# A change to a kernel

A Trainium2 kernel in raw Bass. Each change is traced through the code before it is run; then its result is given, and at the end why.

## The inputs

From the reference program:

~~~python
D_MODEL = 1024
BATCH = 1
SEQ = 512
DEPTH = 2
GRID_W = 64
CTX_LEN = 256
N_MIXERS = 4
KIND_POOL = 0
KIND_CONV = 1
KIND_MLA = 2
KIND_DIFF = 3
ATTN_KINDS = (KIND_MLA, KIND_DIFF)
Q_BLOCK = 128
ROPE_BASE = 10000.0
NORM_EPS = 1e-6
D_FF = 4 * D_MODEL
POOL_WINDOWS = (2, 4, 8, 16)
POOL_GROUP = D_MODEL // len(POOL_WINDOWS)
CONV_WIDTH = 3
MLA_HEADS = D_MODEL // 128
MLA_NOPE = 128
MLA_ROPE = 64
MLA_V = 128
MLA_Q_LORA = 3 * D_MODEL // 8
MLA_KV_LORA = D_MODEL // 4
MLA_SCALE = (MLA_NOPE + MLA_ROPE) ** -0.5
DIFF_HEADS = D_MODEL // 128
DIFF_HEAD_DIM = D_MODEL // (2 * DIFF_HEADS)
DIFF_SCALE = DIFF_HEAD_DIM ** -0.5
kernel_name = "hybrid_interleaved_diffusion_trunk"
_drawn_inputs = setup_inputs
def setup_inputs(seed: int = 0) -> dict:
    key = jax.random.key(seed)
    k = jax.random.split(key, 24)
    def nrm(i, shape, scale):
        return jax.random.normal(k[i], shape, jnp.float32) * scale
    n_pool = len(range(KIND_POOL, DEPTH, N_MIXERS))
    n_conv = len(range(KIND_CONV, DEPTH, N_MIXERS))
    n_mla = len(range(KIND_MLA, DEPTH, N_MIXERS))
    n_diff = len(range(KIND_DIFF, DEPTH, N_MIXERS))
    D = D_MODEL
    return dict(
        x=nrm(0, (BATCH, SEQ, D), 1.0),
        c=nrm(1, (BATCH, D), 1.0),
        ctx=nrm(2, (BATCH, CTX_LEN, D), 1.0),
        c_ctx=nrm(3, (D,), 1.0),
        ada_w=nrm(4, (DEPTH, D, 6 * D), 0.5 * D ** -0.5),
        ada_b=nrm(5, (DEPTH, 6 * D), 0.02),
        norm_g=1.0 + nrm(6, (DEPTH, 4, D), 0.05),
        ffn_w1=nrm(7, (DEPTH, D, D_FF), D ** -0.5),
        ffn_w2=nrm(8, (DEPTH, D_FF, D), D_FF ** -0.5),
        pool_w=nrm(9, (n_pool, len(POOL_WINDOWS), POOL_GROUP, POOL_GROUP), POOL_GROUP ** -0.5),
        pool_scale=1.0 + nrm(10, (n_pool, D), 0.1),
        conv_in_w=nrm(11, (n_conv, D, 3 * D), D ** -0.5),
        conv_w=nrm(12, (n_conv, CONV_WIDTH, D), CONV_WIDTH ** -0.5),
        conv_out_w=nrm(13, (n_conv, D, D), D ** -0.5),
        mla_w_down=nrm(14, (n_mla, D, MLA_Q_LORA + MLA_KV_LORA + MLA_ROPE), D ** -0.5),
        mla_g_q=1.0 + nrm(15, (n_mla, MLA_Q_LORA), 0.05),
        mla_g_kv=1.0 + nrm(16, (n_mla, MLA_KV_LORA), 0.05),
        mla_w_uq=nrm(17, (n_mla, MLA_Q_LORA, MLA_HEADS * (MLA_NOPE + MLA_ROPE)), MLA_Q_LORA ** -0.5),
        mla_w_ukv=nrm(18, (n_mla, MLA_KV_LORA, MLA_HEADS * (MLA_NOPE + MLA_V)), MLA_KV_LORA ** -0.5),
        mla_w_o=nrm(19, (n_mla, MLA_HEADS * MLA_V, D), (MLA_HEADS * MLA_V) ** -0.5),
        diff_w_qkv=nrm(20, (n_diff, D, 3 * D), D ** -0.5),
        diff_lambda=nrm(21, (n_diff, 4, DIFF_HEAD_DIM), 0.1),
        diff_g_subln=1.0 + nrm(22, (n_diff, 2 * DIFF_HEAD_DIM), 0.05),
        diff_w_o=nrm(23, (n_diff, D, D), D ** -0.5),
    )
def setup_inputs(seed=0):
    import zlib
    import numpy as np
    out = dict(_drawn_inputs(seed))
    spreads = {}
    factors = {}
    for name, (base, spread) in spreads.items():
        noise = np.random.default_rng([zlib.crc32(name.encode()), seed]).standard_normal(out[name].shape)
        drawn = base * np.exp(spread * noise) if base else spread * noise
        out[name] = __import__('jax').numpy.asarray(drawn.astype(out[name].dtype))
    for name, factor in factors.items():
        out[name] = (out[name] * factor).astype(out[name].dtype)
    return out
~~~

## The kernel

This version passes the check below. Parts that the changes do not touch are left out, as marked.

~~~python
from contextlib import ExitStack
import concourse.bass as bass
from concourse import mybir
F32 = mybir.dt.float32
F32R = mybir.dt.float32r
ALU = mybir.AluOpType
ACT = mybir.ActivationFunctionType
P = 128
D = 1024
NC = D // P
T = 512
NT = T // P
H = D // 2
Q = D // 4
FF = 4096
# ... lines 16 to 22 stand in the diff
Q_UNITS = 8
POOL_U = 0
FFN_U = (1, 1 + 4 * Q_UNITS + 16)
CONV_U = 1 + 4 * Q_UNITS
OUT_U = CONV_U + 12
UNITS = FFN_U[1] + 4 * Q_UNITS
RAW_SLOTS, W_SLOTS = 2, 3
# ... lines 30 to 35 left out
SHIFT_M, SCALE_M, GATE_M, SHIFT_F, SCALE_F, GATE_F = range(6)
# ... lines 37 to 40 left out
LATER_SEGS = ((0, GATE_F), (1, SCALE_M), (1, SHIFT_M), (1, GATE_M), (1, SCALE_F), (1, SHIFT_F), (1, GATE_F))
ADA_SLOTS = 3
LATER_AT = [4 + i for i in range(24)] + [28, 28, 29, 29, 30, 30, 35, 35] + [36 + i // 2 for i in range(16)] + [52 + i for i in range(8)]
ROW_AT_UNIT = [LATER_AT[NC * s + NC - 1] + 1 for s in range(len(LATER_SEGS))]
ROW_AT = {LATER_AT[NC * s + NC - 1] + 1: s for s in range(len(LATER_SEGS))}
V_SHIFT, V_SCALE, V_FSHIFT, V_FSCALE, V_G, V_FG, V_CONV, V_END = 0, 8, 16, 24, 32, 40, 48, 72
# ... lines 47 to 51 left out
def trunk(nc, x, c, ada_w, ada_b, norm_g, ffn_w1, ffn_w2, pool_w, pool_scale, conv_in_w, conv_w, conv_out_w, out):
    with ExitStack() as ctx:
        def sb(name, shape, dt=F32, stack=ctx):
            return stack.enter_context(nc.sbuf_tensor(name, shape, dt))
        def sem(name):
            return ctx.enter_context(nc.semaphore(name))
        xs = sb("xs", [P, NT, D])
        y = sb("y", [P, NT * D])
        in_hi = sb("in_hi", [P, NC, T], F32R)
        in_lo = sb("in_lo", [P, NC, T], F32R)
        with ExitStack() as early:
            xn_tok = sb("xn_tok", [P, NT * D], F32, early)
            win = sb("win", [P, NC, T], F32, early)
        mid_hi = sb("mid_hi", [P, NC, T], F32R)
        mid_lo = sb("mid_lo", [P, NC, T], F32R)
# ... lines 67 to 74 stand in the diff
        w_hi, w_lo = w_parts[:, :, 0, :], w_parts[:, :, 1, :]
        ada_raw = sb("ada_raw", [P, ADA_SLOTS, D])
        ada_sum = sb("ada_sum", [P, 2, D])
        mod_rows = sb("mod_rows", [P, 2, D])
# ... lines 79 to 85 stand in the diff
        c_col = sb("c_col", [P, NC])
        mod = sb("mod", [P, 7, NC])
        silu_t = sb("silu_t", [P, 4, NC])
        st = sb("st", [P, 4, NT, 8])
        st0 = sb("st0", [P, 9, NT])
        st_y = sb("st_y", [P, NT, 4])
        ident = sb("ident", [P, P])
        ones = sb("ones", [P, P])
        picks = sb("picks", [P, P])
        eps = sb("eps", [P, 1])
        ps = ctx.enter_context(nc.psum_tensor("ps", [P, 8, T], F32))
        rows_dram = nc.dram_tensor("rows_dram", (len(LATER_SEGS), D), F32, kind="Internal").ap()
        y_feat = y[:, :].rearrange("p (n t) -> p n t", n=NC)
        y_tok = y[:, :].rearrange("p (j d) -> p j d", j=NT)
        g_row = ada_raw[:, 2, :]
        xn_in = xn_fm[:, :, PAD:PAD + T]
        xn = xn_tok[:, :].rearrange("p (j d) -> p j d", j=NT)
        xt = xn_tok[:, :].rearrange("p (n t) -> p n t", n=NC)
        a_row, sh_row = mod_rows[:, 0, :], mod_rows[:, 1, :]
        vec_rows = work[0:V_END, 0, 0:P]
        ada_rows_sb, silu_wide = cu, cu[:, 0, Q:2 * Q].rearrange("p (k m) -> p k m", k=NC)
        junk = work
        A, SH, A_BY_W, TMP, A_F, SH_F, TMP_F = (mod[:, i, :] for i in range(7))
        c_in, vec_in, row_in, out_done = sem("c_in"), sem("vec_in"), sem("row_in"), sem("out_done")
        x_in = [sem(f"x_in{j}") for j in range(NT)]
        raw_in = [sem(f"raw_in{s}") for s in range(RAW_SLOTS)]
        pre_in = [sem(f"pre_in{s}") for s in range(6)]
        ada_in = [sem(f"ada_in{s}") for s in range(ADA_SLOTS)]
# ... lines 114 to 129 stand in the diff
        ada_used, sum_zero, row_summed, row_made, row_out = sem("ada_used"), sem("sum_zero"), sem("row_summed"), sem("row_made"), sem("row_out")
        gate_in, a_in, sh_in = sem("gate_in"), sem("a_in"), sem("sh_in")
        w_hi_ready, w_lo_ready, unit_done, bank_done = sem("w_hi_ready"), sem("w_lo_ready"), sem("unit_done"), sem("bank_done")
        relu_done, hid_hi, hid_sq, hid_lo = sem("relu_done"), sem("hid_hi"), sem("hid_sq"), sem("hid_lo")
        y_sum, y_sq, y_eps, y_rms, y_rcp = sem("y_sum"), sem("y_sq"), sem("y_eps"), sem("y_rms"), sem("y_rcp")
        v_ready, x_new, x_sq, x_rms, x_rcp = sem("v_ready"), sem("x_new"), sem("x_sq"), sem("x_rms"), sem("x_rcp")
        h_scaled, h_full, h_turned, h_hi, h_lo = sem("h_scaled"), sem("h_full"), sem("h_turned"), sem("h_hi"), sem("h_lo")
        c_copied, cu_ready, cu_pad = sem("c_copied"), sem("cu_ready"), sem("cu_pad")
        z_mid, z_left, z_ready = sem("z_mid"), sem("z_left"), sem("z_ready")
        gated, g_hi, g_lo = sem("gated"), sem("g_hi"), sem("g_lo")
        block = ctx.enter_context(nc.Block())
        def raw_value(u):
            n = 0
            for v in range(u % RAW_SLOTS, u + 1, RAW_SLOTS):
                n += 32 if CONV_U <= v < OUT_U and (v - CONV_U) // 2 in CV_GROUPS else 16
            return n
# ... lines 146 to 162 left out
        def quarter(n):
            return slice(n * Q, (n + 1) * Q)
        def pool_banks(g):
            at = 0 if g % 2 == 0 else 4
            return ps[:, at:at + 2, :].rearrange("p a (t n) -> p (a t) n", n=Q)
# ... lines 168 to 202 left out
        def y_half(b, t, h):
            if b == 2:
                return bank(LAST_PAIRS[2][h], t)
            return y_tok[:, t, half(h)]
# ... lines 207 to 212 left out
        FIRST_COPIED = ((0, 2), (0, 3), (1, 2), (1, 3))
        FIRST_MADE = ((0, 0), (1, 0), (0, 1), (1, 1), 2, 3)
        FIRST_BANK = {(0, 0): 6, (1, 0): 6, (0, 1): 6, (0, 2): 7, (0, 3): 7, (1, 2): 7, (1, 3): 7, (1, 1): 7}
        def first_part(side, pair):
# ... lines 217 to 233 stand in the diff
                    sp.wait_ge(ada_done, before[-1] + 1)
                seg, part = PRE[i]
                sp.dma_start(pre_slot(i), ada_rows(0)[:, :, seg * D + part * Q:seg * D + (part + 1) * Q]).then_inc(pre_in[PRE_SLOTS[i]], 16)
            def load_ada(i):
                if i < ADA_SLOTS:
                    sp.wait_ge(ada_done, len(PRE))
                else:
                    sp.wait_ge(ada_used, i - ADA_SLOTS + 1)
                layer, seg = LATER_SEGS[i // NC]
                sp.dma_start(ada_raw[:, i % ADA_SLOTS, :], ada_rows(layer)[:, i % NC, seg * D:(seg + 1) * D]).then_inc(ada_in[i % ADA_SLOTS], 16)
            def load(u):
                if u == 1:
                    sp.wait_ge(ada_done, 1 + max(i for i in range(PRE_F) if PRE_SLOTS[i] == 0))
                elif u > 1:
                    sp.wait_ge(w_lo_ready, u - 1)
                done = raw_in[u % RAW_SLOTS]
# ... lines 250 to 252 left out
                elif CONV_U <= u < OUT_U:
                    g, kk = (u - CONV_U) // 2, (u - CONV_U) % 2
# ... lines 255 to 263 left out
                elif OUT_U <= u < FFN_U[1]:
                    g, kk = (u - OUT_U) // 2, (u - OUT_U) % 2
                    sp.dma_start(raw_cols(u), w_rows(conv_out_w[0, kk * UK * P:(kk + 1) * UK * P, g * UN:(g + 1) * UN])).then_inc(done, 16)
                else:
                    layer = 0 if u < CONV_U else 1
                    q, j = (u - FFN_U[layer]) // Q_UNITS, (u - FFN_U[layer]) % Q_UNITS
                    if layer == 0 and q == 0 and j < 4:
                        kk, n = j // 2, j % 2
                    else:
                        kk, n = j % 2, j // 2
                    if j < 4:
                        src = ffn_w1[layer, kk * UK * P:(kk + 1) * UK * P, q * QF + n * UN:q * QF + (n + 1) * UN]
                    else:
                        src = ffn_w2[layer, q * QF + kk * UK * P:q * QF + (kk + 1) * UK * P, (n - 2) * UN:(n - 1) * UN]
# ... lines 278 to 303 left out
        def _(pe):
# ... lines 305 to 321 left out
            def sum_row(u, p, free):
# ... lines 323 to 325 left out
                for j in range(4):
                    mm = nc.tensor.matmul(bank(p + 1, 3)[32 * j:32 * (j + 1), 0:Q], ones[:, 0:32], ada_sum[:, s % 2, quarter(j)],
# ... lines 328 to 348 left out
            def first_pair(b, u, p, cols=COLS):
                for side in (0, 1):
                    tokens = toks(2 * side, 2)
# ... lines 352 to 386 left out
            def turn_tokens(b, t):
# ... lines 388 to 394 left out
                at = turn_bank(b, t)
# ... lines 396 to 457 left out
            def add_up(i):
                pe.wait_ge(pre_in[PRE_SLOTS[i]], pre_value(i))
                if i >= 2:
                    if PRE[i - 2][0] == GATE_M:
                        pe.wait_ge(gate_sums, i - 2 - PRE_GATE + 1)
                    else:
                        pe.wait_ge(cols_read, cols_value(i - 2))
                if PRE[i][0] == GATE_M:
                    pe.wait_ge(row_in, 16 * 3)
                    nc.tensor.matmul(ps[0:32, pre_bank(i), 0:Q], ones[0:1, 0:32], gate_row[0:1, quarter(PRE[i][1])], start=True, stop=False)
                for k in range(NC):
                    j = k % 4
                    mm = nc.tensor.matmul(ps[32 * j:32 * (j + 1), pre_bank(i), 0:Q], silu_wide[:, k, :], pre_slot(i)[:, k, :],
                                          start=k < 4 and not (PRE[i][0] == GATE_M and j == 0), stop=k >= 4)
                mm.then_inc(ada_done, 1)
            def turn_up(i):
                row = ada_rows_sb[:, i % 2, 0:Q]
                if PRE[i][0] == GATE_M:
                    part = PRE[i][1]
                    pe.wait_ge(gate_sums, part + 1)
                    if part >= 2:
                        pe.wait_ge(y0_gated, part - 1)
                    mm = nc.tensor.matmul(ps[:, 6 + part % 2, 0:Q], picks[:, :], row, start=True, stop=True)
                else:
                    pe.wait_ge(ada_row, cols_value(i))
                    for e in range(2):
                        mm = nc.tensor.matmul(ps[:, pre_bank(i), Q + e:Q + e + 1], row[:, e * P:(e + 1) * P], picks[:, 0:1], start=True, stop=True)
                mm.then_inc(ada_turned, 1)
            def spread(row):
                for e in range(2):
                    mm = nc.tensor.matmul(ps[:, e, :], ones[0:1, :], row[0:1, half(e)], start=True, stop=True)
                mm.then_inc(row_spread, 1)
            def turn_x(j):
                pe.wait_ge(xn_ready, j + 1)
                if j >= 2:
                    pe.wait_ge(xn_copied, j - 1)
                at = 4 + 2 * (j % 2)
# ... lines 495 to 500 stand in the diff
                    pe.wait_ge(y0_copied, g - 1)
                for t in range(NT):
                    for kk in range(2):
                        n = 2 * g + kk
                        mm = three(pool_banks(g)[:, t, :], in_hi[:, n, toks(t)], in_lo[:, n, toks(t)],
                                   w_hi[:, 0, n * Q:(n + 1) * Q], w_lo[:, 0, n * Q:(n + 1) * Q], kk == 0, kk == 1)
                mm.then_inc(pool_done, 1)
            def turn_first(side, pair):
                pe.wait_ge(x1_norm, 2 * side + 2)
                pe.wait_ge(y0_gated, GROUPS)
# ... lines 511 to 513 left out
                elif pair == 1:
# ... lines 515 to 522 left out
            def start_pairs():
# ... lines 524 to 563 left out
                turn_up(PRE_F + 5)
                add_up(PRE_F + 6)
                second_unit(3)
                turn_up(PRE_F + 6)
                add_up(PRE_F + 7)
                turn_up(PRE_F + 7)
# ... lines 570 to 574 left out
                second_unit(1).then_inc(unit_done, 1)
                need_weights(4)
                for m in range(4):
# ... lines 578 to 606 stand in the diff
                turn_up(i)
            ffn(0)
            def conv_free(g, m):
# ... lines 610 to 622 left out
            last_pairs(2, OUT_U, lambda h, t: conv_free(6 + h, t), lambda k: pe.wait_ge(g_lo, k + 1))
            ffn(1)
        @block.scalar
# ... lines 626 to 634 stand in the diff
                p = FFN_P[layer] + q * 4 + k
                for m in range(4):
                    n = 4 * k + m
# ... lines 638 to 642 left out
                    nc.scalar.activation(mid_hi[:, n, :], work[:, n % 2, :], ACT.Square).then_inc(hid_hi, 1)
# ... lines 644 to 667 left out
            def tokens_hi(b, t):
                act.wait_ge(h_turned, tile_value(b, t))
                at = turn_bank(b, t)
                nc.scalar.activation(in_hi[:, :, toks(t)], ps[:, at:at + 2, :].rearrange("p a (n q) -> p (a n) q", q=P), ACT.Copy).then_inc(h_hi, 1)
            def boundary(b):
# ... lines 673 to 683 left out
                split_hi(u + 1)
# ... lines 685 to 687 left out
                split_hi(u + 2)
            def ffn(layer):
                u0 = FFN_U[layer]
                for q in range(QUARTERS):
                    for j in range(Q_UNITS):
                        u = u0 + q * Q_UNITS + j
                        if q == QUARTERS - 1 and j >= 6:
                            break
                        if u > u0:
# ... lines 697 to 704 stand in the diff
                         (norm_g[0, 0:1, :].rearrange("l (r p) -> (l r) p", p=P), NC),
                         (norm_g[0, 2:3, :].rearrange("l (r p) -> (l r) p", p=P), NC),
# ... lines 707 to 713 stand in the diff
            for j in range(NT):
                act.wait_ge(x_in[j], 16)
                nc.scalar.activation(win[:, 2 * j:2 * j + 2, :], xs[:, j, :].rearrange("p (a n) -> p a n", a=2), ACT.Square, accum_out=st0[:, 0, j:j + 1]).then_inc(x0_sq, 1)
                act.wait_ge(x0_sq, j + 1)
                nc.scalar.activation(st0[:, 1, j:j + 1], st0[:, 0, j:j + 1], ACT.Sqrt, bias=eps[:, 0:1], scale=1.0 / D).then_inc(x0_rms, 1)
            act.wait_ge(vec_turned, 1)
            nc.scalar.activation(vec[:, :], ps[:, ADA_BANK, 0:V_END], ACT.Copy).then_inc(vec_ready, 1)
            for j in range(NT):
                act.wait_ge(xn_turned, j + 1)
                at = 4 + 2 * (j % 2)
                nc.scalar.activation(xn_in[:, :, toks(j)], ps[:, at:at + 2, :].rearrange("p a (n q) -> p (a n) q", q=P), ACT.Copy).then_inc(xn_copied, 1)
            def copy_sums(i):
                act.wait_ge(ada_done, i + 1)
                if i >= 2:
                    act.wait_ge(ada_turned, i - 1)
                nc.scalar.activation(ada_rows_sb[:, i % 2, 0:Q], ps[:, pre_bank(i), 0:Q], ACT.Copy).then_inc(ada_row, 1)
            def pool_input(n):
                g = n // 2
                act.wait_ge(mod_step, g + 1)
# ... lines 733 to 751 stand in the diff
                wait_pos(act, x1_sq, t)
                nc.scalar.activation(junk[:, :, :], xs[:, t, :].rearrange("p (a n) -> p a n", a=2), ACT.Square, accum_out=st0[:, 5, t:t + 1]).then_inc(x1_sq, 1)
                act.wait_ge(x1_sq, t + 1)
                nc.scalar.activation(st0[:, 6, t:t + 1], st0[:, 5, t:t + 1], ACT.Sqrt, bias=eps[:, 0:1], scale=1.0 / D).then_inc(x1_rms, 1)
            def copy_first(side, pair):
                act.wait_ge(x1_turned, FIRST_TURNED.index((side, pair)) + 1)
                nc.scalar.activation(xt[first_part(side, pair)], first_turn(side, pair), ACT.Copy).then_inc(xt_copied, 1)
            def first_hi(i):
                act.wait_ge(f_made, i + 1)
                part = first_part(*FIRST_MADE[i]) if i < 4 else (slice(None), slice(2 * FIRST_MADE[i], 2 * FIRST_MADE[i] + 2))
# ... lines 762 to 786 stand in the diff
            pool_input(7)
            diff_hi(6)
            diff_hi(7)
# ... lines 790 to 792 left out
            nc.scalar.activation(st0[:, 3, :], st0[:, 2, :], ACT.Sqrt, bias=eps[:, 0:1], scale=1.0 / D).then_inc(y0_rms, 1)
            split_hi(1)
            first_root(0)
            copy_sums(PRE_F)
            first_root(1)
            copy_sums(PRE_F + 1)
# ... lines 799 to 845 left out
        def _(dve):
# ... lines 847 to 903 left out
            def tokens_lo(b, t):
                dve.wait_ge(h_hi, tile_value(b, t))
                at = turn_bank(b, t)
# ... lines 907 to 933 left out
            def finish_row(s):
                _, seg = LATER_SEGS[s]
                dve.wait_ge(row_summed, s + 1)
                wait_pos(dve, row_out, 16 * s)
                src = bank((ROW_AT_UNIT[s] - 1) // 2 + 1, 3)[:, 0:Q]
# ... lines 939 to 967 left out
            nc.vector.tensor_scalar(silu_t[:, 1, :], silu_t[:, 0, :], 1.0, None, ALU.add).then_inc(silu_step, 1)
            dve.wait_ge(silu_step, 1)
            nc.vector.reciprocal(silu_t[:, 2, :], silu_t[:, 1, :]).then_inc(silu_step, 1)
            dve.wait_ge(silu_step, 2)
# ... lines 972 to 977 stand in the diff
                dve.wait_ge(x0_rcp, j + 1)
                nc.vector.tensor_scalar(xn[:, j, :], xs[:, j, :], st0[:, 8, j:j + 1], None, ALU.mult).then_inc(xn_ready, 1)
# ... lines 980 to 987 stand in the diff
            norm_x(2)
            for i in (2, 3):
# ... lines 990 to 1001 stand in the diff
                late = seg in (SHIFT_F, SCALE_F)
                new = ps[:, pre_bank(i), Q:Q + 2]
                dve.wait_ge(ada_turned, i + 1)
                dve.wait_ge(vec_ready, 1)
                if seg in (SHIFT_M, SHIFT_F):
                    at = (V_FSHIFT if late else V_SHIFT) + 2 * part
                    nc.vector.tensor_tensor((SH_F if late else SH)[:, n], new, vec[:, at:at + 2], ALU.add).then_inc(cols_read, 1)
                    return
                tmp, a = (TMP_F, A_F) if late else (TMP, A)
                at = (V_FSCALE if late else V_SCALE) + 2 * part
                nc.vector.tensor_tensor(tmp[:, n], new, vec[:, at:at + 2], ALU.add).then_inc(cols_read, 1)
                dve.wait_ge(cols_read, cols_value(i))
                at = (V_FG if late else V_G) + 2 * part
                nc.vector.scalar_tensor_tensor(out=a[:, n], in0=tmp[:, n], scalar=1.0, in1=vec[:, at:at + 2],
                                               op0=ALU.add, op1=ALU.mult).then_inc(mod_step, 1)
                if not late:
                    dve.wait_ge(mod_step, part + 1)
                    nc.vector.tensor_scalar(A_BY_W[:, n], A[:, n], 1.0 / WINDOWS[part], None, ALU.mult).then_inc(scale_ready, 1)
# ... lines 1020 to 1030 stand in the diff
                nc.vector.scalar_tensor_tensor(out=in_lo[:, n, :], in0=win[:, n, :], scalar=SH[:, n:n + 1], in1=in_hi[:, n, :].bitcast(F32),
                                               op0=ALU.add, op1=ALU.subtract).then_inc(d_lo, 1)
            def gate_copy(part):
                i = PRE_GATE + part
# ... lines 1035 to 1044 stand in the diff
                dve.wait_ge(y0_gated, GROUPS)
                nc.vector.scalar_tensor_tensor(out=xs[:, t, :], in0=y_tok[:, t, :], scalar=st0[:, 4, t:t + 1], in1=xs[:, t, :],
                                               op0=ALU.mult, op1=ALU.add).then_inc(x1_new, 1)
            def first_norm(t):
# ... lines 1049 to 1051 left out
                nc.vector.tensor_scalar(y_tok[:, t, :], xs[:, t, :], st0[:, 7, t:t + 1], None, ALU.mult).then_inc(x1_norm, 1)
            def first_input(i):
# ... lines 1054 to 1057 left out
                else:
                    pair, part = FIRST_MADE[i], slice(0, T)
# ... lines 1060 to 1062 left out
                for e in range(2):
                    n = 2 * pair + e
                    src = first_turn(side, pair)[:, e, :] if i < 4 else xt[:, n, part]
                    op = nc.vector.tensor_scalar(xt[:, n, part], src, A_F[:, n:n + 1], SH_F[:, n:n + 1], ALU.mult, ALU.add)
                op.then_inc(f_made, 1)
            def first_lo(i):
# ... lines 1069 to 1110 stand in the diff
            nc.vector.tensor_tensor(st_y[:, :, 0:2], st_y[:, :, 0:2], st_y[:, :, 2:4], ALU.add).then_inc(y0_sum, 1)
            dve.wait_ge(y0_sum, 1)
            nc.vector.tensor_tensor(st0[:, 2, :], st_y[:, :, 0], st_y[:, :, 1], ALU.add).then_inc(y0_sum, 1)
            group_gate(3)
# ... lines 1115 to 1118 left out
            columns(PRE_F)
# ... lines 1120 to 1122 left out
            columns(PRE_F + 1)
# ... lines 1124 to 1150 left out
            for g in range(6):
# ... lines 1152 to 1166 left out
                else:
                    for m in range(4):
# ... lines 1169 to 1171 left out
                        nc.vector.tensor_tensor(y_feat[:, n, :], y_feat[:, n, :], bank(CONV_P + g, m), ALU.mult).then_inc(gated, 1)
# ... lines 1173 to 1178 left out
            for t in range(NT):
                finish_y(3, t)
                y_recip(3, t)
                for h in range(2):
                    nc.vector.scalar_tensor_tensor(out=xs[:, t, half(h)], in0=y_tok[:, t, half(h)], scalar=stat(3, t, 4), in1=xs[:, t, half(h)],
# ... lines 1184 to 1227 stand in the diff
                nc.gpsimd.memset(ada_sum[:, s % 2, :], 0.0).then_inc(sum_zero, 1)
                zeroed[0] += 1
                pool.wait_ge(sum_zero, zeroed[0])
                pool.dma_start(ada_sum[0:1, s % 2, :], ada_b[layer:layer + 1, seg * D:(seg + 1) * D]).then_inc(bias_in[s % 2], 16)
            def next_g(layer, n):
                for j in range(4):
                    pool.dma_start(g_four[32 * j:32 * (j + 1), :], norm_g[layer, n:n + 1, quarter(j)].to_broadcast([32, Q])).then_inc(g_in, 16)
# ... lines 1235 to 1239 left out
            nc.gpsimd.memset(cu[:, :, T + 1:T + 2], 0.0).then_inc(cu_pad, 1)
# ... lines 1241 to 1282 left out
~~~

## The check

Each version is built for the chip and then run in the instruction-level simulator with its race detector on. The run must end, and the outputs must be finite and agree with the reference within bounds. A version can fail by a data race, a semaphore race, a deadlock, NaN or inf, wrong values, a read of memory that it has not written, or a refusal by the build. The simulator fills memory that was never written with NaN and refuses most reads of bytes that still belong to an earlier tile. The race detector takes semaphore waits and drains, with what follows from them, as order. Queue order serves between TensorE's matmuls and transposes, except in the row-tile case below; on another engine it does not order a compute instruction's write after an earlier compute instruction's read, whatever the distance. It also counts as data races, when nothing orders them, two engines on one PSUM bank and 32-partition quadrant, reads included; two matmuls from different row tiles of one tiling mode into one bank and quadrant; and two Pool instructions in which different Q7 cores both read or both write the same 16 partitions, the cores being counted from each operand's start partition. A wait on an engine's compute instruction covers its earlier compute instructions. Most reads of SBUF or PSUM bytes last written under another tensor's name are refused, padding included.

## Change 1, to the kernel above

~~~diff
--- before.py
+++ after.py
@@ -16,7 +16,10 @@
 EPS = 1e-6
 WINDOWS = (2, 4, 8, 16)
 GROUPS = len(WINDOWS)
-PAD = WINDOWS[-1] // 2
+BAND_GROUP = 2
+BAND_CHUNK = 2 * BAND_GROUP
+BAND = P - 1 + WINDOWS[-1]
+PAD = WINDOWS[BAND_GROUP - 1] // 2
 UK, UN = 4, 512
 QUARTERS = 4
 QF = FF // QUARTERS
@@ -67,8 +70,10 @@
         raw = sb("raw", [P, RAW_SLOTS, UK * UN])
         with ExitStack() as early:
             sb("pool_unit", [P, 2 * UK * UN], F32, early)
-            sb("unused", [P, 2 * W_SLOTS * UK * UN - 2 * UK * UN - (4 + NC) * (T + 2 * PAD) - D], F32, early)
-            sums = [sb(f"sums{i}", [P, 2, T + 2 * PAD], F32, early) for i in range(2)]
+            sb("unused", [P, 2 * W_SLOTS * UK * UN - 2 * UK * UN - (2 + NC) * (T + 2 * PAD) - D - 6 * BAND - T], F32, early)
+            zero = sb("zero", [P, T], F32R, early)
+            bands = sb("bands", [P, 3, GROUPS - BAND_GROUP, BAND], F32, early)
+            pairs = sb("pairs", [P, 2, T + 2 * PAD], F32, early)
             pool_row = sb("pool_row", [P, D], F32, early)
             xn_fm = sb("xn_fm", [P, NC, T + 2 * PAD], F32, early)
         w_parts = sb("w_parts", [P, W_SLOTS, 2, UK * UN], F32R)
@@ -79,7 +84,6 @@
         gate_row = sb("gate_row", [P, D])
         fin = sb("fin", [P, Q])
         g_four = sb("g_four", [P, Q])
-        edge = sb("edge", [P, 2 * sum(WINDOWS)])
         work = sb("work", [P, 2, T])
         cu = sb("cu", [P, 2, T + 2])
         vec = sb("vec", [P, V_END])
@@ -114,16 +118,18 @@
         bias_in = [sem(f"bias_in{s}") for s in range(2)]
         g_in = sem("g_in")
         ones_ready, ident_zero, ident_ready, eps_ready, picks_step = sem("ones_ready"), sem("ident_zero"), sem("ident_ready"), sem("eps_ready"), sem("picks_step")
-        pads_ready, edge_ready, row_spread, row_wide = sem("pads_ready"), sem("edge_ready"), sem("row_spread"), sem("row_wide")
+        zero_ready = sem("zero_ready")
+        pads_ready, row_spread, row_wide = sem("pads_ready"), sem("row_spread"), sem("row_wide")
+        bands_one, bands_step, ends_copied, ends_ready = sem("bands_one"), sem("bands_step"), sem("ends_copied"), sem("ends_ready")
         vec_turned, vec_ready = sem("vec_turned"), sem("vec_ready")
         exp_ready, silu_step, silu_ready = sem("exp_ready"), sem("silu_step"), sem("silu_ready")
         x0_sq, x0_rms, x0_rcp, xn_ready = sem("x0_sq"), sem("x0_rms"), sem("x0_rcp"), sem("xn_ready")
         xn_turned, xn_copied = sem("xn_turned"), sem("xn_copied")
-        two_step, sum_step, pairs_read, win_ready = sem("two_step"), sem("sum_step"), sem("pairs_read"), sem("win_ready")
+        two_step, four_step, windowed = sem("two_step"), sem("four_step"), sem("windowed")
         ada_done, ada_row, ada_turned, cols_read, mod_step = sem("ada_done"), sem("ada_row"), sem("ada_turned"), sem("cols_read"), sem("mod_step")
         scale_ready = sem("scale_ready")
         pool_h, pool_diff, d_hi, d_lo = sem("pool_h"), sem("pool_diff"), sem("d_hi"), sem("d_lo")
-        pool_scaled, pool_done, gate_sums = sem("pool_scaled"), sem("pool_done"), sem("gate_sums")
+        pool_done, gate_sums = sem("pool_done"), sem("gate_sums")
         y0_sq, y0_copied, y0_gated, y0_sum, y0_rms, y0_rcp = sem("y0_sq"), sem("y0_copied"), sem("y0_gated"), sem("y0_sum"), sem("y0_rms"), sem("y0_rcp")
         x1_new, x1_sq, x1_rms, x1_rcp, x1_norm = sem("x1_new"), sem("x1_sq"), sem("x1_rms"), sem("x1_rcp"), sem("x1_norm")
         x1_turned, xt_copied, f_made, f_hi, f_lo = sem("x1_turned"), sem("xt_copied"), sem("f_made"), sem("f_hi"), sem("f_lo")
@@ -217,17 +223,16 @@
             return (slice(None), slice(2 * pair, 2 * pair + 2), toks(2 * side, 2))
         def first_turn(side, pair):
             return ps[:, FIRST_BANK[side, pair], :].rearrange("p (n t) -> p n t", n=2)
-        def edges(g):
-            w = WINDOWS[g]
-            at = 2 * sum(WINDOWS[:g])
-            left = [(t, t + w // 2) for t in range(w // 2)]
-            right = [(t, T - t + w // 2) for t in range(T - w // 2 + 1, T)]
-            return [(at, left)] + ([(at + w, right)] if right else [])
+        def edges(w):
+            return [(t, t + w // 2) for t in range(w // 2)], [(t, T - t + w // 2) for t in range(T - w // 2 + 1, T)]
         @block.sync
         def _(sp):
             sp.dma_start(c_col[:, :], c.rearrange("l (p k) -> p (l k)", k=NC)).then_inc(c_in, 16)
             for j in range(NT):
                 sp.dma_start(xs[:, j, :], x[0, j * P:(j + 1) * P, :]).then_inc(x_in[j], 16)
+            sp.dma_start(pool_row[0:1, :], pool_scale[0:1, :]).then_inc(row_in, 16)
+            sp.dma_start(g_row[0:1, :], norm_g[0, 1:2, :]).then_inc(row_in, 16)
+            sp.dma_start(gate_row[0:1, :], ada_b[0:1, GATE_M * D:(GATE_M + 1) * D]).then_inc(row_in, 16)
             def load_pre(i):
                 before = [b for b in range(i) if PRE_SLOTS[b] == PRE_SLOTS[i]]
                 if before:
@@ -495,6 +500,23 @@
                 for n in range(NC):
                     tr = nc.tensor.transpose(ps[:, at + n // 4, (n % 4) * P:(n % 4 + 1) * P], xn[:, j, n * P:(n + 1) * P], ident[:, :])
                 tr.then_inc(xn_turned, 1)
+            def window(n):
+                i = n // 2 - BAND_GROUP
+                w = WINDOWS[n // 2]
+                left = w // 2 - 1
+                pe.wait_ge(ends_ready, 1)
+                pe.wait_ge(zero_ready, 1)
+                if n < BAND_CHUNK + 2:
+                    pe.wait_ge(xn_copied, NT)
+                else:
+                    pe.wait_ge(pool_diff, n - 1)
+                nc.tensor.matmul(ps[:, 6 + n % 2, :], zero[0:1, 0:P], zero[0:1, :], start=True, stop=False)
+                for j in range(NT):
+                    a, b = left if j == 0 else 0, P + left if j == NT - 1 else P - 1 + w
+                    table = bands[:, 1 if j == 0 else 2 if j == NT - 1 else 0, i, a:b]
+                    mm = nc.tensor.matmul(ps[:, 6 + n % 2, j * P - left + a:j * P - left + b], xn[:, j, n * P:(n + 1) * P], table,
+                                          start=False, stop=j == NT - 1)
+                mm.then_inc(windowed, 1)
             def pool_group(g):
                 pe.wait_ge(d_lo, 2 * g + 2)
                 if g >= 2:
@@ -578,29 +600,44 @@
                     for k in range(UK):
                         last = feat_products(4, k, m, 1, UK + k, COLS, ALL, False, k == UK - 1)
                     last.then_inc(bank_done, 1)
-            pe.wait_ge(ones_ready, 1)
-            pe.wait_ge(row_in, 16 * 3)
-            spread(pool_row)
             pe.wait_ge(ident_ready, 1)
             pe.wait_ge(vec_in, 16 * 5)
             nc.tensor.transpose(ps[:, ADA_BANK, 0:V_END], vec_rows, ident[0:V_END, 0:V_END]).then_inc(vec_turned, 1)
             for j in range(NT):
                 turn_x(j)
+            pe.wait_ge(ones_ready, 1)
+            pe.wait_ge(row_in, 16 * 3)
+            spread(pool_row)
+            pe.wait_ge(silu_ready, 1)
+            pe.wait_ge(vec_ready, 1)
+            add_up(0)
+            window(4)
+            turn_up(0)
+            add_up(1)
+            window(5)
+            turn_up(1)
             pe.wait_ge(row_wide, 1)
             spread(g_row)
-            pe.wait_ge(silu_ready, 1)
-            pe.wait_ge(vec_ready, 1)
-            for i in range(4):
+            for i in (2, 3):
                 add_up(i)
                 turn_up(i)
             pe.wait_ge(row_wide, 2)
             need_weights(POOL_U)
-            for g in range(1, GROUPS):
-                add_up(2 * g + 2)
-                pool_group(g - 1)
-                turn_up(2 * g + 2)
-                add_up(2 * g + 3)
-                turn_up(2 * g + 3)
+            pool_group(0)
+            for i in (4, 5):
+                add_up(i)
+                turn_up(i)
+            pool_group(1)
+            add_up(6)
+            turn_up(6)
+            window(6)
+            window(7)
+            add_up(7)
+            turn_up(7)
+            pool_group(2)
+            for i in (8, 9):
+                add_up(i)
+                turn_up(i)
             pool_group(3)
             for i in range(10, PRE_F + 2):
                 add_up(i)
@@ -626,9 +663,7 @@
         def _(act):
             def split_hi(u):
                 act.wait_ge(raw_in[u % RAW_SLOTS], raw_value(u))
-                if u == POOL_U:
-                    act.wait_ge(pool_scaled, 2)
-                elif u >= W_SLOTS:
+                if u >= W_SLOTS:
                     wait_unit(act, u - W_SLOTS)
                 nc.scalar.activation(w_hi[:, u % W_SLOTS, :], raw[:, u % RAW_SLOTS, :], ACT.Copy).then_inc(w_hi_ready, 1)
             def hidden(layer, q, k):
@@ -697,8 +732,6 @@
                             split_hi(u + 2)
                         if j in (1, 3):
                             hidden(layer, q, j // 2)
-            act.dma_start(pool_row[0:1, :], pool_scale[0:1, :]).then_inc(row_in, 16)
-            act.dma_start(g_row[0:1, :], norm_g[0, 1:2, :]).then_inc(row_in, 16)
             at = 0
             for v, n in ((ada_b[0:1, 0:2 * D].rearrange("l (r p) -> (l r) p", p=P), 2 * NC),
                          (ada_b[0:1, 3 * D:5 * D].rearrange("l (r p) -> (l r) p", p=P), 2 * NC),
@@ -707,7 +740,6 @@
                          (conv_w.rearrange("l w (r p) -> (l w r) p", p=P), 3 * NC)):
                 act.dma_start(vec_rows[at:at + n, :], v).then_inc(vec_in, 16)
                 at += n
-            act.dma_start(gate_row[0:1, :], ada_b[0:1, GATE_M * D:(GATE_M + 1) * D]).then_inc(row_in, 16)
             act.wait_ge(c_in, 16)
             nc.scalar.activation(silu_t[:, 0, :], c_col[:, :], ACT.Exp, scale=-1.0).then_inc(exp_ready, 1)
             act.wait_ge(eps_ready, 1)
@@ -733,19 +765,20 @@
                 act.wait_ge(cols_read, 2 * g + 2)
                 if g == 0:
                     act.wait_ge(two_step, 1)
-                else:
-                    act.wait_ge(pairs_read, g)
+                elif g < BAND_GROUP:
+                    act.wait_ge(four_step, 1)
+                else:
+                    act.wait_ge(xn_copied, NT)
                 nc.scalar.activation(xn_in[:, n, :], xn_in[:, n, :], ACT.Identity, bias=SH[:, n:n + 1], scale=A[:, n:n + 1]).then_inc(pool_h, 1)
             def diff_hi(n):
                 act.wait_ge(pool_diff, n + 1)
                 nc.scalar.activation(in_hi[:, n, :], win[:, n, :], ACT.Identity, bias=SH[:, n:n + 1]).then_inc(d_hi, 1)
             def group_squares(g):
-                act.wait_ge(pool_done, g + 1)
+                act.wait_ge(y0_copied, g + 1)
                 wait_pos(act, y0_sq, NT * g)
                 for t in range(NT):
-                    nc.scalar.activation(junk[:, t // 2, (t % 2) * Q:(t % 2 + 1) * Q], pool_banks(g)[:, t, :], ACT.Square,
+                    nc.scalar.activation(junk[:, t // 2, (t % 2) * Q:(t % 2 + 1) * Q], y_tok[:, t, quarter(g)], ACT.Square,
                                          accum_out=st_y[:, t, g:g + 1]).then_inc(y0_sq, 1)
-                nc.scalar.activation(y_tok[:, :, quarter(g)], pool_banks(g), ACT.Copy).then_inc(y0_copied, 1)
             def first_root(t):
                 act.wait_ge(x1_new, t + 1)
                 act.wait_ge(y0_sq, NT * GROUPS)
@@ -762,25 +795,25 @@
                 nc.scalar.activation(in_hi[part], xt[part], ACT.Copy).then_inc(f_hi, 1)
             copy_sums(0)
             copy_sums(1)
+            split_hi(POOL_U)
             pool_input(0)
             pool_input(1)
             copy_sums(2)
             diff_hi(0)
             diff_hi(1)
-            split_hi(POOL_U)
             copy_sums(3)
             pool_input(2)
             pool_input(3)
-            copy_sums(4)
             diff_hi(2)
             diff_hi(3)
+            copy_sums(4)
             group_squares(0)
             copy_sums(5)
             pool_input(4)
             pool_input(5)
-            copy_sums(6)
             diff_hi(4)
             diff_hi(5)
+            copy_sums(6)
             group_squares(1)
             copy_sums(7)
             pool_input(6)
@@ -972,6 +1005,9 @@
             nc.vector.tensor_tensor(silu_t[:, 3, :], silu_t[:, 2, :], c_col[:, :], ALU.mult).then_inc(silu_step, 1)
             dve.wait_ge(silu_step, 3)
             nc.vector.tensor_copy(silu_wide[:, :, :], silu_t[:, 3, :].unsqueeze(2).to_broadcast([P, NC, 32])).then_inc(silu_ready, 1)
+            def row_on_all(i, row):
+                dve.wait_ge(row_spread, i + 1)
+                nc.vector.tensor_copy(row.rearrange("p (a n) -> p a n", a=2), ps[:, 0:2, :]).then_inc(row_wide, 1)
             def norm_x(j):
                 dve.wait_ge(x0_rms, j + 1)
                 nc.vector.reciprocal(st0[:, 8, j:j + 1], st0[:, 1, j:j + 1]).then_inc(x0_rcp, 1)
@@ -980,8 +1016,18 @@
             def row_on_all(i, row):
                 dve.wait_ge(row_spread, i + 1)
                 nc.vector.tensor_copy(row.rearrange("p (a n) -> p a n", a=2), ps[:, 0:2, :]).then_inc(row_wide, 1)
+            dve.wait_ge(bands_step, 2)
+            for e in (1, 2):
+                nc.vector.tensor_copy(bands[:, e, :, :], bands[:, 0, :, :]).then_inc(ends_copied, 1)
+            dve.wait_ge(ends_copied, 2)
+            for i, w in enumerate(WINDOWS[BAND_GROUP:]):
+                left = w // 2 - 1
+                for e, tokens in enumerate(edges(w)):
+                    for t, count in tokens:
+                        c = t % P + left
+                        op = nc.vector.tensor_scalar(bands[:, 1 + e, i, c:c + 1], bands[:, 0, i, c:c + 1], w / count, None, ALU.mult)
+            op.then_inc(ends_ready, 1)
             norm_x(0)
-            row_on_all(0, pool_row[:, :])
             norm_x(1)
             dve.wait_ge(ident_ready, 1)
             nc.vector.tensor_tensor(picks[:, :], ident[:, 0:1].to_broadcast([P, P]), ident[:, 32:33].to_broadcast([P, P]), ALU.add).then_inc(picks_step, 1)
@@ -990,12 +1036,21 @@
                 dve.wait_ge(picks_step, i - 1)
                 nc.vector.tensor_tensor(picks[:, :], picks[:, :], ident[:, 32 * i:32 * i + 1].to_broadcast([P, P]), ALU.add).then_inc(picks_step, 1)
             norm_x(3)
-            row_on_all(1, g_row)
-            dve.wait_ge(pads_ready, 1)
-            dve.wait_ge(xn_copied, NT)
-            nc.vector.tensor_tensor(win[:, 0:2, :], xn_fm[:, 0:2, PAD - 1:PAD - 1 + T], xn_fm[:, 0:2, PAD:PAD + T], ALU.add).then_inc(two_step, 1)
-            dve.wait_ge(two_step, 1)
-            nc.vector.tensor_scalar(win[:, 0:2, 0:1], win[:, 0:2, 0:1], 2.0, None, ALU.mult).then_inc(two_step, 1)
+            def two_tokens():
+                dve.wait_ge(pads_ready, 1)
+                dve.wait_ge(xn_copied, NT)
+                nc.vector.tensor_tensor(win[:, 0:2, :], xn_fm[:, 0:2, PAD - 1:PAD - 1 + T], xn_fm[:, 0:2, PAD:PAD + T], ALU.add).then_inc(two_step, 1)
+                dve.wait_ge(two_step, 1)
+                nc.vector.tensor_scalar(win[:, 0:2, 0:1], win[:, 0:2, 0:1], 2.0, None, ALU.mult).then_inc(two_step, 1)
+            def four_tokens():
+                nc.vector.tensor_tensor(pairs[:, :, 0:T + 2], xn_fm[:, 2:4, PAD - 2:PAD + T], xn_fm[:, 2:4, PAD - 1:PAD + T + 1], ALU.add).then_inc(four_step, 1)
+                dve.wait_ge(four_step, 1)
+                nc.vector.tensor_tensor(win[:, 2:4, :], pairs[:, :, 0:T], pairs[:, :, 2:T + 2], ALU.add).then_inc(four_step, 1)
+                dve.wait_ge(four_step, 2)
+                for tokens in edges(4):
+                    for t, count in tokens:
+                        op = nc.vector.tensor_scalar(win[:, 2:4, t:t + 1], win[:, 2:4, t:t + 1], 4 / count, None, ALU.mult)
+                op.then_inc(four_step, 1)
             def columns(i):
                 seg, part = PRE[i]
                 n = slice(2 * part, 2 * part + 2)
@@ -1020,11 +1075,14 @@
             def diff(n):
                 dve.wait_ge(pool_h, n + 1)
                 dve.wait_ge(mod_step, n // 2 + 1)
+                src = win[:, n, :] if n < BAND_CHUNK else ps[:, 6 + n % 2, :]
                 if n < 2:
                     dve.wait_ge(two_step, 2)
-                else:
-                    dve.wait_ge(win_ready, n // 2)
-                nc.vector.scalar_tensor_tensor(out=win[:, n, :], in0=win[:, n, :], scalar=A_BY_W[:, n:n + 1], in1=xn_in[:, n, :],
+                elif n < BAND_CHUNK:
+                    dve.wait_ge(four_step, 3)
+                else:
+                    dve.wait_ge(windowed, n - BAND_CHUNK + 1)
+                nc.vector.scalar_tensor_tensor(out=win[:, n, :], in0=src, scalar=A_BY_W[:, n:n + 1], in1=xn_in[:, n, :],
                                                op0=ALU.mult, op1=ALU.subtract).then_inc(pool_diff, 1)
             def diff_lo(n):
                 dve.wait_ge(d_hi, n + 1)
@@ -1035,10 +1093,14 @@
                 dve.wait_ge(ada_done, i + 1)
                 dve.wait_ge(ada_turned, i - 1)
                 nc.vector.tensor_tensor(ada_rows_sb[:, i % 2, 0:Q], ps[:, pre_bank(i), 0:Q], g_row[:, quarter(part)], ALU.mult).then_inc(gate_sums, 1)
+            def group_out(g):
+                dve.wait_ge(pool_done, g + 1)
+                nc.vector.tensor_tensor(y_tok[:, :, quarter(g)], pool_banks(g), pool_row[:, quarter(g)].unsqueeze(1).to_broadcast([P, NT, Q]),
+                                        ALU.mult).then_inc(y0_copied, 1)
             def group_gate(g):
                 dve.wait_ge(ada_turned, PRE_GATE + g + 1)
                 gate = ps[:, 6 + g % 2, 0:Q].unsqueeze(1).to_broadcast([P, NT, Q])
-                dve.wait_ge(y0_copied, g + 1)
+                dve.wait_ge(y0_sq, NT * (g + 1))
                 nc.vector.tensor_tensor(y_tok[:, :, quarter(g)], y_tok[:, :, quarter(g)], gate, ALU.mult).then_inc(y0_gated, 1)
             def first_x(t):
                 dve.wait_ge(y0_rcp, 1)
@@ -1069,42 +1131,44 @@
                 dve.wait_ge(f_hi, i + 1)
                 part = first_part(*FIRST_MADE[i]) if i < 4 else (slice(None), slice(2 * FIRST_MADE[i], 2 * FIRST_MADE[i] + 2))
                 nc.vector.tensor_tensor(in_lo[part], xt[part], in_hi[part].bitcast(F32), ALU.subtract).then_inc(f_lo, 1)
+            row_on_all(0, pool_row[:, :])
+            two_tokens()
             columns(0)
             columns(1)
-            dve.wait_ge(raw_in[0], raw_value(POOL_U))
-            weights = raw[:, 0, :].rearrange("p (g k n) -> p g k n", g=GROUPS, k=2)
-            dve.wait_ge(row_wide, 1)
-            for kk in range(2):
-                nc.vector.tensor_tensor(weights[:, :, kk, :], weights[:, :, kk, :], pool_row[:, :].rearrange("p (g n) -> p g n", g=GROUPS),
-                                        ALU.mult).then_inc(pool_scaled, 1)
+            four_tokens()
             diff(0)
             diff(1)
-            columns(2)
+            row_on_all(1, g_row)
             diff_lo(0)
             diff_lo(1)
             split_lo(POOL_U)
+            columns(2)
             columns(3)
             diff(2)
             diff(3)
-            columns(4)
             diff_lo(2)
             diff_lo(3)
+            columns(4)
+            group_out(0)
             columns(5)
             diff(4)
             diff(5)
-            columns(6)
             diff_lo(4)
             diff_lo(5)
+            columns(6)
+            group_out(1)
             columns(7)
             diff(6)
             diff(7)
-            gate_copy(0)
             diff_lo(6)
             diff_lo(7)
+            gate_copy(0)
+            group_out(2)
+            group_gate(0)
             gate_copy(1)
-            group_gate(0)
             group_gate(1)
             gate_copy(2)
+            group_out(3)
             group_gate(2)
             gate_copy(3)
             dve.wait_ge(y0_sq, NT * GROUPS)
@@ -1184,44 +1248,24 @@
                                                    op0=ALU.mult, op1=ALU.add).then_inc(x_new, 1)
         @block.gpsimd
         def _(pool):
-            nc.gpsimd.memset(ones[:, :], 1.0).then_inc(ones_ready, 1)
+            nc.gpsimd.memset(bands[:, 0, :, :], 1.0).then_inc(bands_one, 1)
             nc.gpsimd.memset(ident[:, :], 0.0).then_inc(ident_zero, 1)
             nc.gpsimd.memset(eps[:, :], EPS).then_inc(eps_ready, 1)
             pool.wait_ge(ident_zero, 1)
             nc.gpsimd.affine_select(out=ident[:, :], in_=ident[:, :], compare_op=ALU.not_equal, fill=1.0, base=0,
                                     pattern=[[-1, P]], channel_multiplier=1).then_inc(ident_ready, 1)
+            pool.wait_ge(bands_one, 1)
+            nc.gpsimd.affine_select(out=bands[:, 0, :, :], in_=bands[:, 0, :, :], compare_op=ALU.is_ge, fill=0.0, base=0,
+                                    pattern=[[0, GROUPS - BAND_GROUP], [1, BAND]], channel_multiplier=-1).then_inc(bands_step, 1)
+            pool.wait_ge(bands_step, 1)
+            for i, w in enumerate(WINDOWS[BAND_GROUP:]):
+                op = nc.gpsimd.affine_select(out=bands[:, 0, i, :], in_=bands[:, 0, i, :], compare_op=ALU.is_ge, fill=0.0, base=w - 1,
+                                             pattern=[[-1, BAND]], channel_multiplier=1)
+            op.then_inc(bands_step, 1)
+            nc.gpsimd.memset(ones[:, :], 1.0).then_inc(ones_ready, 1)
+            nc.gpsimd.memset(zero[0:1, :].bitcast(F32), 0.0).then_inc(zero_ready, 1)
             nc.gpsimd.memset(xn_fm[:, :, 0:PAD], 0.0)
             nc.gpsimd.memset(xn_fm[:, :, PAD + T:], 0.0).then_inc(pads_ready, 1)
-            for g in range(1, GROUPS):
-                for at, tokens in edges(g):
-                    for i, (_, count) in enumerate(tokens):
-                        op = nc.gpsimd.memset(edge[:, at + i:at + i + 1], WINDOWS[g] / count)
-            op.then_inc(edge_ready, 1)
-            pool.wait_ge(xn_copied, NT)
-            pool.wait_ge(pads_ready, 1)
-            pool.wait_ge(edge_ready, 1)
-            done = [0]
-            def add_windows(g):
-                w, n = WINDOWS[g], slice(2 * g, 2 * g + 2)
-                length = T + w - 2
-                at = PAD - w // 2
-                nc.gpsimd.tensor_tensor(sums[0][:, :, 0:length], xn_fm[:, n, at:at + length], xn_fm[:, n, at + 1:at + 1 + length], ALU.add).then_inc(pairs_read, 1)
-                pool.wait_ge(pairs_read, g)
-                shift, level = 2, 0
-                while shift < w:
-                    src = sums[level % 2]
-                    length -= shift
-                    o = win[:, n, :] if 2 * shift == w else sums[(level + 1) % 2][:, :, 0:length]
-                    nc.gpsimd.tensor_tensor(o, src[:, :, 0:length], src[:, :, shift:shift + length], ALU.add).then_inc(sum_step, 1)
-                    done[0] += 1
-                    pool.wait_ge(sum_step, done[0])
-                    shift, level = 2 * shift, level + 1
-                for at, tokens in edges(g):
-                    t, m = tokens[0][0], len(tokens)
-                    op = nc.gpsimd.tensor_tensor(win[:, n, t:t + m], win[:, n, t:t + m], edge[:, at:at + m].unsqueeze(1).to_broadcast([P, 2, m]), ALU.mult)
-                op.then_inc(win_ready, 1)
-            for g in range(1, GROUPS):
-                add_windows(g)
             zeroed, gs = [0], [0]
             def clear_sum(s):
                 layer, seg = LATER_SEGS[s]
~~~

### Trace

1. Inventory, in diff order.
 - Constants: BAND = 143, PAD falls from 8 to 2.
 - Early tensors: `zero`, `bands`, `pairs` replace `sums`; `edge` goes.
 - Semaphores: seven new ones, five removed.
 - SP: takes the three `row_in` DMAs from ACT.
 - PE: `window(n)` for chunks 4..7 in banks 6 and 7; the preamble is reordered.
 - ACT: `split_hi(POOL_U)` moves earlier without `pool_scaled`; `pool_input` has new waits; `group_squares` reads `y_tok`.
 - DVE: bands' ends, `two_tokens`, `four_tokens`, `diff` from PSUM, `group_out`; the weight scaling goes.
 - Pool: builds the bands and drops the window sums.

2. Layout of the early region in floats. `w_parts` is 3*2*2048 = 12288. `unused` = 12288 - 4096 - 10*516 - 1024 - 858 - 512 = 638. Offsets are zero 4734, bands 5246, pairs 6104, pool_row 7136, xn_fm 8160, end 12288. The total matches exactly. Slot 1 of `w_parts` covers 4096..8192, so it holds everything new.

3. Does `split_hi(1)` or `split_lo(1)` overwrite `pool_row`, now read as late as `group_out(3)`? ACT issues `split_hi(1)` after the `y0_rms` Sqrt, whose input follows DVE's `wait_ge(y0_sq, NT * GROUPS)`. `y0_sq` 16 needs `group_squares(3)`, which waits `y0_copied` 4, the increment of `group_out(3)`. DVE waited on that same count, so its own later write is ordered by semaphore and not merely by queue. The bands' PE reads end at `windowed` 4, which DVE waits for in `diff(7)`. Closed.

4. Band values. The first select keeps c - p >= 0, the second w - 1 - c + p >= 0, so row p is one for c in p..p+w-1. Output column is j*128 - left + c with left = w/2 - 1, so output t sums tokens t-w/2 .. t+w/2-1, as `two_tokens` does with t-1 and t. For w = 16: j=0 takes c 7..143, columns 0..136; j=1 columns 121..264; j=3 takes c 0..135, columns 377..512. All stay inside the 512-column bank. Edge t=0 scales column c=7 by 16/8. Right edges t = 505..511 need tokens from 497, all in j=3. Values agree.

5. Four-token windows: `pairs[t]` = x[t-2]+x[t-1], and `pairs[t]+pairs[t+2]` covers t-2..t+1. The second slice ends at PAD+T+1 = 515, below 516. Edges t = 0, 1, 511 are distinct columns, after `four_step` 2; `diff(2)` waits for 3. The in-place `pool_input(2)` waits `four_step` 1, which follows both reads of xn_fm; pads come through `pads_ready`.

6. Who writes each new operand? Pool's last select gives `bands_step` 2 and covers the i=0 select; DVE waits for 2, copies ends, waits `ends_copied` 2, scales, and increments `ends_ready`, which PE awaits. `zero[0:1]` is written on partition 0 and only that partition is read, after `zero_ready`. The stationary `xn` was awaited by `turn_x`; xt overwrites it only after later PE work signals `x1_turned`.

7. PSUM accumulation. The zero matmul starts with M = 128 and N = 512: it clears the bank's bits and sets all columns, so overlapping bands add. The Trainium skill's PSUM page states that a matmul without `first_mm` adds where the bit is set. Between TensorE instructions queue order serves. The K=1 matmul followed by K=128 ones does not pair two row positions of one tiling mode.

8. Banks 6 and 7. `turn_x` used them; `window(4)` and `window(5)` wait `xn_copied` 4. `window(6)` waits `pool_diff` 5, the read of bank 6 by `diff(4)`; `window(7)` waits 6, that of `diff(5)`. The gate's `turn_up(8)` writes bank 6 after `gate_sums` 1, which DVE issues after `diff(7)`, covering both reads. `pool_group(2)` on banks 0,1 waits `y0_copied` 1 and `pool_group(3)` on banks 4,5 waits 2; `group_out` now gives those. Closed.

9. Deadlock, first trips. `row_on_all(0)` needs `spread(pool_row)`, after `turn_x(3)`, which needs `norm_x(3)`, earlier on DVE. `add_up(0)`, `turn_up(0)`, `copy_sums(0)` and `columns(0)` chain. `row_on_all(1)` follows `diff(1)`, which needs `pool_h` 2 and no later PE step. ACT's `split_hi(POOL_U)` now stands before `copy_sums(2)`; SP's place for that load is left out, so whether an `ada_done` wait of 4 precedes it is not decidable here.

10. Middle and last trips. `group_squares(0)` needs `group_out(0)`, after `columns(4)`, fed by `copy_sums(4)`, which ACT issued before. `window(6)` needs only `diff(4)`, which follows `columns(5)` and `turn_up(5)`, before `pool_group(1)` on PE. `columns(7)` follows `copy_sums(7)`, behind `group_squares(1)`, behind `group_out(1)` after `columns(6)` and `turn_up(6)`. `gate_copy(0)` needs `add_up(8)`, after `pool_group(2)` at `d_lo` 6. `group_gate(2)` needs `y0_sq` 12, through `y0_copied` 3. No cycle.

11. `group_out` writes `y_tok`, ACT squares it, and `group_gate` waits `y0_sq` 4(g+1) before rewriting it in place. Scaling the output by `pool_row` equals scaling weight columns, and squares are of scaled values as before. Operands are one PSUM and one SBUF tensor, legal on VectorE; so are those of `diff`. Pool touches only SBUF, and every new Pool operand starts at partition 0.

12. Is the F32R operand `zero`, written by memset through `bitcast(F32)`, acceptable to the build? Zero is exact in either format and the bytes bear the same tensor name. The Trainium skill does not say whether the builder demands an F32R producer. This remains the open risk.

13. The local `c` in the DVE function hides the argument `c`; printed DVE lines use only `c_col`. The second `row_on_all` repeats the first. The `row_in` total stays 48, and every printed wait on it is for 48.

14. Forecast: no failing line was found. The riskiest new access is the late read of `pool_row` beneath slot 1, closed by `y0_copied` into `y0_sq` 16. The residue is the build's view of `zero` and the unseen SP order.

Verdict before the run: it passes the check (chance of passing: 77 in 100).

### Result

The version failed with a data race.

~~~text
RaceCondition: Single-core race (core 0)
WRITE(ada_raw) without proper synchronization with prior op WRITE(xn_fm) which is Pool instruction #16, but this WRITE is only synchronized with Pool instructions through #4. The current op is SDMA packets on HWDGE queue of SP (qSPDynamicHW) engines 0,1,2,3,4,5,6,7,8,9,10,11,12,13,14,15 (#12 on engine 0).
Prior Instruction I-7903 :  PL Memset out=[dt.float32@xn_fm_set+514:[[4128, 128], [516, 8], [1, 2]]] mode=Const constant=0  update:S[pads_ready]++1
Current Instruction I-64 :  SP DMACopy out=[dt.float32@ada_raw_set:[[3072, 128], [256, 8], [1, 256]]] in=[dt.float32@in_ada_w_dram_set+256:[[6144, 1024], [1, 1], [1, 256]]] queue=qSPDynamicHW mode=Copy oob_is_err=True cce_op=AluOpType.bypass single_packet=False ant_dge_precooked=False  update:S[pre_in1]+=16
~~~

## Trying a fix

Pool's #16, the `pads_ready` memset of the last two columns of `xn_fm`, shares bytes with SP's unordered `pre_in1` DMA into `ada_raw`, the tensor behind `w_parts`. Trace step 2 added raw sizes to 12288 floats. At a 32-byte granule per partition, `unused` (638 floats, 2552 bytes) takes 640 and `bands` (858, 3432 bytes) takes 864. The early tensors therefore end at 12296, and the last eight floats of chunk 7 lie on `ada_raw`. The old `unused` and `sums` were whole granules; the new `unused` line set the overrun off. The repair has to fit the rounded sizes inside `w_parts`. A wait on SP would leave one tensor overwriting the other. Taking 30 floats from `unused`, the only unaccessed tensor, leaves 608 and room for rounding.

~~~diff
--- before.py
+++ after.py
@@ -71,5 +71,5 @@
         with ExitStack() as early:
             sb("pool_unit", [P, 2 * UK * UN], F32, early)
-            sb("unused", [P, 2 * W_SLOTS * UK * UN - 2 * UK * UN - (2 + NC) * (T + 2 * PAD) - D - 6 * BAND - T], F32, early)
+            sb("unused", [P, 2 * W_SLOTS * UK * UN - 2 * UK * UN - (2 + NC) * (T + 2 * PAD) - D - 6 * (BAND + 5) - T], F32, early)
             zero = sb("zero", [P, T], F32R, early)
             bands = sb("bands", [P, 3, GROUPS - BAND_GROUP, BAND], F32, early)
~~~

At 32 bytes the region now ends at 4096 + 608 + 512 + 864 + 1032 + 1024 + 4128 = 12264, and even at 128 bytes it ends at 12288, so `ada_raw` is clear. `xn_fm` starts at 8136, a little deeper under slot 1, whose writes already follow `y0_sq` 16. The early race may have hidden a later fault: SP's unprinted place for the `POOL_U` load against ACT's earlier `split_hi(POOL_U)`. Chance of passing: 73 in 100.

The patched version passed the check.

The pass confirms that the early region no longer reaches `ada_raw`; it does not settle the rounding step, and the patched version was not run on a chip. The patch cures the fault by separating the addresses and gives up nothing but spare floats. "the only unaccessed tensor" is false: `pool_unit` is not accessed by name either. Nothing else printed needs mending.

## Why change 1 failed

The allocator's rounding decides the case: in this region the next tensor starts past the size rounded up, so an exact float sum proves a fit only when every size before the last is a whole step. The step is inferred, 32 bytes likely; 16 would overlap too. Before the change every early size was such a multiple. With these addresses a run on a chip could give wrong values: ACT's copies into chunk 7 and the DMA'd weights could corrupt each other.

The trace in hindsight. Step 2 went wrong: "The total matches exactly." Its float sum is correct, but it assumed that tensors pack with no rounding and read an exact fit as safety. Its offsets from `zero` on, and its end at 12288, are therefore not the allocated ones. The printed sizes warned of it: 638*4 and 858*4 bytes leave remainders of 24 and 8 over 32. With zero slack, any rounding pushes `xn_fm` into its neighbour.

Step 6 then looked at writers by tensor name and did not ask which live tensor follows the region. Step 14 named `pool_row` under slot 1 as the riskiest access, but the exposed place was the outer end of `xn_fm`.

The doubt in step 12 about `zero` was unfounded for this check: its declaration and use stand in the patched version too. The unseen SP order, left open in steps 9 and 14, did not deadlock in the passing run either.

To carry over. When a change resizes tensors that are laid by hand under a later tensor, round each size up to the allocator's step in bytes before adding them. Then compare the rounded total with the covering tensor's size and name the live tensor that begins there.
